# A change to a kernel

A Trainium2 kernel in raw Bass. Each change is traced through the code before it is run; then its result is given, and at the end why.

## The inputs

From the reference program:

~~~python
D_MODEL = 1024
BATCH = 1
SEQ = 512
DEPTH = 2
CHUNK = 64
Q_BLOCK = 128
EPS = 1e-6
NEG_INF = -1e30
MLA_HEADS = 8
QK_NOPE = 64
QK_ROPE = 32
V_HEAD = 64
Q_LORA = 256
KV_LORA = 128
ROPE_THETA = 10000.0
MLA_WIDTH = MLA_HEADS * V_HEAD
POOL_WINDOWS = (2, 4, 8, 16)
POOL_GROUPS = 4
POOL_GROUP_DIM = 64
POOL_WIDTH = POOL_GROUPS * POOL_GROUP_DIM
POOL_MAX_WIN = 16
SGU_BLOCK = 128
SGU_GROUPS = 4
SGU_GROUP_DIM = 64
SGU_WIDTH = SGU_GROUPS * SGU_GROUP_DIM
CONV_K = 3
CONV_WIDTH = 256
N_BRANCH = 4
D_FF = ((8 * D_MODEL + 3 * 256 - 1) // (3 * 256)) * 256
IN_SIZES = (Q_LORA, KV_LORA, QK_ROPE, POOL_WIDTH, SGU_WIDTH, SGU_WIDTH,
            CONV_WIDTH, CONV_WIDTH, CONV_WIDTH, N_BRANCH * D_MODEL)
IN_WIDTH = sum(IN_SIZES)
N_A = DEPTH // 2
N_B = DEPTH - N_A
LEFT_CHUNKS = 8
BAND = (LEFT_CHUNKS + 1) * CHUNK
PAD = LEFT_CHUNKS * CHUNK
D_RNN = D_MODEL
LRU_BLOCKS = 8
LRU_BW = D_RNN // LRU_BLOCKS
CONV_W = 4
LRU_C = 8.0
N_HEADS = 16
HEAD_DIM = D_MODEL // N_HEADS
def setup_inputs(seed=0):
    out = dict(first_inputs(seed))
    for name, value in second_inputs(seed + 1).items():
        if name != "x":
            out[name + "_2"] = value
    return out
def setup_inputs(seed=0):
    import zlib
    import numpy as np
    out = dict(_drawn_inputs(seed))
    spreads = {}
    factors = {'g_cq': 6.738,
     'g_ckv': 4.102,
     'a_norm_2': 4.298,
     'a_conv_b_2': 3.94,
     'a_b_gate_2': 8.0,
     'kv_norm_2': 8.0,
     'k_norm_2': 8.0,
     'b_norm_2': 8.0,
     'b_q_norm_2': 8.0,
     'b_rel_bias_2': 8.0}
    for name, (base, spread) in spreads.items():
        noise = np.random.default_rng([zlib.crc32(name.encode()), seed]).standard_normal(out[name].shape)
        drawn = base * np.exp(spread * noise) if base else spread * noise
        out[name] = __import__('jax').numpy.asarray(drawn.astype(out[name].dtype))
    for name, factor in factors.items():
        out[name] = (out[name] * factor).astype(out[name].dtype)
    return out
~~~

## The kernel

This version passes the check below. Parts that the changes do not touch are left out, as marked.

~~~python
import concourse.bass as bass
from concourse import mybir
from contextlib import ExitStack
F32 = mybir.dt.float32
F32R = mybir.dt.float32r
ALU = mybir.AluOpType
ACT = mybir.ActivationFunctionType
AX = mybir.AxisListType
P = 128
S = 512
D = 1024
DT = D // P
# ... lines 13 to 18 left out
UNIT = 8 * P
# ... lines 20 to 23 left out
WSLOTS = 4
# ... lines 25 to 80 left out
def build(nc, xT, w_all, vecs, cossin, win_fix, pool_w, sgu_wT, sgu_b, sgu_g, bias2, outT):
# ... lines 82 to 90 left out
    KB = 1024
    X = at("X", [P, DT, S], F32, room(16 * KB))
    w_hi = at("w_hi", [P, WSLOTS, UNIT], F32R, room(WSLOTS * 4 * KB))
    ow = room(WSLOTS * 4 * KB)
    w_raw = at("w_raw", [P, WSLOTS, UNIT], F32, ow)
    w_lo = at("w_lo", [P, WSLOTS, UNIT], F32R, ow)
# ... lines 97 to 173 left out
    with ctx:
# ... lines 175 to 178 left out
        w_hi_ready, w_lo_ready, w_used, unit_out = sem("w_hi_ready"), sem("w_lo_ready"), sem("w_used"), sem("unit_out")
        w_lo_half = sem("w_lo_half")
# ... lines 181 to 214 left out
        st_sum, st_hi, st_lo = sem("st_sum"), sem("st_hi"), sem("st_lo")
# ... lines 216 to 219 left out
        def f(ap):
            return ap.bitcast(F32)
# ... lines 222 to 281 left out
        def pair_unit(U0, i, w, j=0):
            return i * 16 + (U0 + 4 + 4 * w + j)
# ... lines 284 to 289 left out
        def up_unit(U0, j):
            return U0 + j if j < 4 else U0 + 4 * (j // 2) - 4 + j % 2
# ... lines 292 to 301 left out
        block = ctx.enter_context(nc.Block())
        @block.sync
        def _(eng):
            eng.dma_start(V[:], vecs).then_inc(consts_loaded, 16)
            eng.dma_start(w_raw[:, 0, :], w_all[0]).then_inc(w_loaded[0], 16)
            for k in range(DT):
                eng.dma_start(X[:, k, :], xT[k * P:(k + 1) * P, :]).then_inc(x_loaded[k], 16)
            for s in range(1, WSLOTS):
                eng.dma_start(w_raw[:, s, :], w_all[s]).then_inc(w_loaded[s], 16)
            eng.dma_start(CS[:], cossin).then_inc(tables_loaded, 16)
            eng.dma_start(winfix[:], win_fix).then_inc(tables_loaded, 16)
            with eng.Fori(1, NU // WSLOTS) as i:
                for s in range(WSLOTS):
                    eng.wait_ge(w_used, i * WSLOTS + (s - WSLOTS + 1))
                    eng.dma_start(w_raw[:, s, :], w_all[bass.ds(i * WSLOTS + s, 1)].rearrange("o p n -> (o p) n")).then_inc(w_loaded[s], 16)
            for k in range(DT):
                eng.wait_ge(x_done, XDONE["mlp1"] + k + 1)
                eng.dma_start(outT[k * P:(k + 1) * P, :], X[:, k, :]).then_inc(stored, 16)
            eng.wait_ge(stored, 16 * DT)
        @block.gpsimd
        def _(eng):
            made = [0]
            def make(ins):
                made[0] += 1
                ins.then_inc(consts_made, 1)
                eng.wait_ge(consts_made, made[0])
            make(eng.memset(ident[:], 0.0))
            make(eng.affine_select(out=ident[:], in_=ident[:], compare_op=ALU.not_equal, fill=1.0, base=0,
                                   pattern=[[-1, P]], channel_multiplier=1))
            make(eng.memset(ones[:], 1.0))
            make(eng.memset(ones64[:], 0.0))
            make(eng.memset(ones64[0:64, 0:64], 1.0))
            make(eng.memset(ones64[64:128, 64:128], 1.0))
            for rows, value, lo in ((Qh[96:128, :], 1.0, 0), (Kh[96:128, :], NEG, 64)):
                make(eng.memset(rows, value))
                make(eng.affine_select(out=rows, in_=rows, compare_op=ALU.is_ge, fill=0.0, base=-lo,
                                       pattern=[[1, S]], channel_multiplier=-P))
                make(eng.affine_select(out=rows, in_=rows, compare_op=ALU.is_ge, fill=0.0, base=lo + 63,
                                       pattern=[[-1, S]], channel_multiplier=P))
            def low(u, s):
                eng.wait_ge(w_hi_ready, u + 1)
                nc.gpsimd.tensor_tensor(w_lo[:, s, 0:UNIT // 2], w_raw[:, s, 0:UNIT // 2], f(w_hi[:, s, 0:UNIT // 2]),
                                        ALU.subtract).then_inc(w_lo_half, 1)
                nc.gpsimd.tensor_tensor(w_lo[:, s, UNIT // 2:UNIT], w_raw[:, s, UNIT // 2:UNIT], f(w_hi[:, s, UNIT // 2:UNIT]),
                                        ALU.subtract).then_inc(w_lo_ready, 1)
            def lows(a, b):
                first, last = -(-a // WSLOTS), b // WSLOTS
                for u in range(a, first * WSLOTS):
                    low(u, u % WSLOTS)
                with eng.Fori(first, last) as i:
                    for s in range(WSLOTS):
                        low(i * WSLOTS + s, s)
                for u in range(last * WSLOTS, b):
                    low(u, u % WSLOTS)
            def pooled(name):
                n, b, pb, t, on_pe = NORMS[name]
                eng.wait_ge(std_ready, n)
                for k in range(t - 1):
                    eng.wait_ge(sqp_ready, pb + k + 1)
                    if k == 0:
                        i = nc.gpsimd.tensor_copy(ACC[:], SQ[:, k % 2, :])
                    else:
                        eng.wait_ge(sq_pooled, pb + k)
                        i = nc.gpsimd.tensor_tensor(ACC[:], ACC[:], SQ[:, k % 2, :], ALU.add)
                    i.then_inc(sq_pooled, 1)
                eng.wait_ge(sq_pooled, pb + t - 1)
                eng.sem_inc(sq_pooled, 1)
# ... lines 369 to 379 stand in the diff
                        eng.wait_ge(st_hi, q * 3 + (m + 1))
                    nc.gpsimd.tensor_tensor(sums_of(E_lo, w, o), sums_of(E_raw, w, o), f(E_hi[:, w % 2, o:o + 1, :]),
                                            ALU.subtract).then_inc(st_lo if m else w_lo_ready, 1)
            def low_mlp(n, U0):
                def window(i, w):
                    low_pair(n, U0, i, w)
                    for j in (2, 3):
                        low(pair_unit(U0, i, w, j), (U0 + j) % WSLOTS)
                for w in range(PLAIN, 4):
                    window(0, w)
                with eng.Fori(1, QUARTERS - 1) as i:
                    for w in range(4):
                        window(i, w)
                window(QUARTERS - 1, 0)
                for u in range(U0 + 56, U0 + U_MLP):
                    low(u, u % WSLOTS)
            at = 0
            for name, u0 in DOUBLE:
                lows(at, u0 + 4)
                pooled(name)
                at = u0 + 4
            lows(at, UM0 + 4 + 4 * PLAIN)
            low_mlp(0, UM0)
            lows(UK, UO)
            low(UO, 0)
            low(UO + 1, 1)
            def widened(h):
                eng.wait_ge(inv_ready, h + 1)
                if h >= 2:
                    eng.wait_ge(t_done, 2 * H1 + h - 1)
                nc.gpsimd.tensor_copy(spread_inv[:, h % 2, :].rearrange("p (q c) -> p q c", c=64),
                                      st[:, h % 2, 12:16, None].to_broadcast([P, 4, 64])).then_inc(inv_wide, 1)
            widened(0)
            widened(1)
            for h in range(H2):
                if h + 2 < H2:
                    widened(h + 2)
                eng.wait_ge(hi_ready, SPLIT["att2"] + h + 1)
                nc.gpsimd.tensor_tensor(of_tiles(Y_lo, h // 2, h), scaled2(h), f(of_tiles(Y_hi, h // 2, h)), ALU.subtract).then_inc(lo_ready, 1)
                if h in (4, 7):
                    low(UO + 2 + (h > 4), 2 + (h > 4))
            lows(UO + 4, UM1 + 4 + 4 * PLAIN)
            low_mlp(1, UM1)
        @block.scalar
        def _(act):
            def split_weights(u, c):
                if isinstance(u, int) and u >= NU:
                    return
                act.wait_ge(w_loaded[c % WSLOTS], (u - (c % WSLOTS)) * (16 // WSLOTS) + 16)
                nc.scalar.activation(w_hi[:, c % WSLOTS, :], w_raw[:, c % WSLOTS, :], ACT.Copy).then_inc(w_hi_ready, 1)
            def tick(u, c=None):
                split_weights(u + AHEAD, (u if c is None else c) + AHEAD)
            def norm_tile(name, src, ready, k, split, dst):
                n, b, pb, t, on_pe = NORMS[name]
                if ready is x_loaded:
                    act.wait_ge(x_loaded[k], 16)
                else:
                    act.wait_ge(ready[0], ready[1] + k + 1)
                if on_pe:
                    nc.scalar.activation(dst(k), src(k), ACT.Copy, scale=v(name, k)).then_inc(hi_ready, 1)
                    if k >= 2:
                        act.wait_ge(sq_pooled, pb + k - 1)
                    nc.scalar.activation(SQ[:, k % 2, :], src(k), ACT.Square).then_inc(sqp_ready, 1)
                    return
                if b + k >= 2:
                    act.wait_ge(sq_added, b + k - 1)
                nc.scalar.activation(SQ[:, (b + k) % 2, :], src(k), ACT.Square).then_inc(sq_ready, 1)
                if split:
                    nc.scalar.activation(dst(k), src(k), ACT.Copy, scale=v(name, k)).then_inc(hi_ready, 1)
            def norm(name, src, ready, d, split=None, dst=None, meanwhile=None, by_token=False, after=None):
                n, b, pb, t, on_pe = NORMS[name]
                for k in range(t):
                    norm_tile(name, src, ready, k, split, dst)
# ... lines 453 to 748 left out
            gelu(7)
            for k in range(3, DT):
                lru_hi(k)
            def tokens_split(n, k):
                nc.scalar.activation(T_raw[:, 0:3:2, k, :], X[:, k, :].rearrange("p (h c) -> p h c", c=HS), ACT.Copy,
                                     scale=v(f"mlp{n}", k)).then_inc(t_raw, 1)
            for k in range(1, DT):
                tick(UAO + k)
                x_tile("mlp0", "a_out")(k - 1)
                if k <= 4:
                    tokens_split(0, k - 1)
            def mlp(n, U0):
                x_tile(f"mlp{n}", "b_out" if n else "a_out")(DT - 1)
                tick(U0)
                norm_root(f"mlp{n}", D)
                def hi_second(i, w):
                    u, c = pair_unit(U0, i, w), U0
                    act.wait_ge(*loads(u, c))
                    nc.scalar.activation(w_hi[:, c % WSLOTS, S:UNIT], w_raw[:, c % WSLOTS, S:UNIT], ACT.Copy).then_inc(w_hi_ready, 1)
                def hi_unit(i, w, j):
                    split_weights(pair_unit(U0, i, w, j), U0 + j)
                def hi_sum(i, w, o, m=1):
                    act.wait_ge(st_sum, pair_at(n, i, w) * 4 + (o + m))
                    nc.scalar.activation(E_hi[:, w % 2, o:o + m, :], sums_of(E_raw, w, o, m), ACT.Copy).then_inc(st_hi, 1)
                def copied(i, w, which):
                    q, u = pair_at(n, i, w), pair_unit(U0, i, w)
                    if which == COPY_G:
                        if not isinstance(q, int) or q:
                            act.wait_ge(st_lin, q * 2)
                        act.wait_ge(w_used, u + 1)
                    elif which == COPY_R1:
                        act.wait_ge(w_used, u + 2)
                    else:
                        act.wait_ge(st_mm, q * 4 + (1 if which == COPY_V else 2))
                    b = {COPY_G: BANK_G, COPY_V: BANK_V}.get(which, BANK_R)
                    nc.scalar.activation(cp[:, which, :], ps[:, b, 0:HS], ACT.Copy).then_inc(st_copy, 1)
                def squared(i, w, a):
                    act.wait_ge(st_lin, pair_at(n, i, w) * 2 + (a + 1))
                    nc.scalar.activation(XS[:, a, :], fb[:, a, :], ACT.Square).then_inc(src_ready, 1)
                    nc.scalar.activation(Y_hi[:, up_tile(w, 1 - a), :], fb[:, a, :], ACT.Square).then_inc(hi_ready, 1)
                def relu(j):
                    act.wait_ge(w_used, up_unit(U0, j) + 1)
                    nc.scalar.activation(fa[:, j % 2, :], ps[:, up_bank(U0, j), :], ACT.Relu).then_inc(f_act, 1)
                def up_hi(j):
                    act.wait_ge(src_ready, SRC[f"mlp{n}"] + j + 1)
                    nc.scalar.activation(Y_hi[:, j % 8, :], XS[:, j % 2, :], ACT.Copy).then_inc(hi_ready, 1)
                def window(i, w, last=False):
                    hi_unit(i, w, 3)
                    copied(i, w, COPY_G)
                    copied(i, w, COPY_R1)
                    copied(i, w, COPY_V)
                    if last:
                        hi_unit(i, w, 4)
                        hi_unit(i, w, 5)
                    else:
                        hi_second(i, w + 1)
                        hi_unit(i, w, 5)
                        hi_sum(i, w + 1, S1_)
                        hi_sum(i, w + 1, S2_)
                    copied(i, w, COPY_R2)
                    if not last:
                        hi_sum(i, w + 1, S4_, 2)
                    squared(i, w, 0)
                    hi_unit(i, w, 6)
                    squared(i, w, 1)
                def hi_tokens(*ts):
                    act.wait_ge(t_sum, n + 1)
# ... lines 816 to 826 stand in the diff
                tick(U0 + 8)
                hi_tokens(1)
                tick(U0 + 9)
                relu(6)
                up_hi(6)
                hi_second(0, PLAIN)
                hi_tokens(2)
                relu(7)
                up_hi(7)
                hi_unit(0, PLAIN, 1)
                hi_sum(0, PLAIN, S1_)
                hi_sum(0, PLAIN, S2_)
                hi_sum(0, PLAIN, S4_, 2)
                hi_unit(0, PLAIN, 2)
                for w in range(PLAIN, 4):
                    window(0, w)
                with act.Fori(1, QUARTERS - 1) as i:
                    for w in range(4):
                        window(i, w)
                window(QUARTERS - 1, 0, True)
                split_weights(U0 + 59, U0 + 59)
                relu(30)
                up_hi(30)
                split_weights(U0 + 60, U0 + 60)
                relu(31)
                up_hi(31)
                split_weights(U0 + 61, U0 + 61)
                split_weights(U0 + 62, U0 + 62)
                for k in range(7):
                    if n == 0:
                        x_tile("kv_norm", "mlp0")(k)
                    if k in (1, 3, 5):
                        split_weights(U0 + 63 + k // 2, U0 + 63 + k // 2)
            mlp(0, UM0)
            act.dma_start(rel_bias[:], bias2).then_inc(bias_loaded, 16)
            x_tile("kv_norm", "mlp0")(DT - 1)
            tick(UK)
            norm_root("kv_norm", D, by_token=True)
            def head_raw(i, u, b, dst, scale):
                act.wait_ge(w_used, u + 1)
                if i >= 2:
                    act.wait_ge(hn_mm, i - 1)
                nc.scalar.activation(SQ[:, i % 2, :], ps[:, b, :], ACT.Square)
                nc.scalar.activation(dst, ps[:, b, :], ACT.Copy, scale=scale).then_inc(hn_sq, 1)
            def head_root(i):
                act.wait_ge(hn_mean, i + 1)
                nc.scalar.activation(hn[:, 1, :], hn[:, 0, :], ACT.Sqrt).then_inc(hn_root, 1)
            def head_row(i):
                act.wait_ge(hn_inv, i + 1)
                if i:
                    act.wait_ge(hn_turned, i)
                nc.scalar.activation(XS[:, 0, :].rearrange("p (n d) -> p n d", d=HD2), hn[:, 2, :, None].to_broadcast([P, 8, HD2]), ACT.Copy).then_inc(hn_row, 1)
            act.wait_ge(sq_added, NORMS["mlp1"][1])
            for t in range(8):
                if t:
                    tick(UK + t)
                    head_root(t - 1)
                    head_row(t - 1)
                head_raw(t, UK + t, (UK + t) % 4, K1[:, t, :], 1.0)
            tick(UVV)
            head_root(7)
            head_row(7)
            for u in range(UVV + 1, UVV + 8):
                tick(u)
                if u >= UVV + 5:
                    for k in range(2 * (u - UVV - 5), 2 * (u - UVV - 5) + 2):
                        act.wait_ge(w_used, u)
# ... lines 894 to 917 left out
        def _(pe):
# ... lines 919 to 923 left out
            def unit(u, c, out, xh, xl, tiles, free, ready=None, squares=None, step=1, made=lo_ready, by_half=False):
                pe.wait_ge(w_lo_half if by_half else w_lo_ready, u + 1)
# ... lines 926 to 928 left out
                for k in range(tiles):
# ... lines 930 to 933 left out
                    if by_half and k == tiles // 2:
                        pe.wait_ge(w_lo_ready, u + 1)
                    m = three(out, w_hi[:, s, k * P:(k + 1) * P], w_lo[:, s, k * P:(k + 1) * P], xh(k), xl(k), k == 0, k == tiles - 1)
                m.then_inc(w_used, 1)
            def product(u, k, xh, xl):
                s = u % WSLOTS
                return three(ps[:, s, :], w_hi[:, s, k * P:(k + 1) * P], w_lo[:, s, k * P:(k + 1) * P], xh(k), xl(k), k == 0, k == DT - 1)
            def high_products(u, k, xh):
                s = u % WSLOTS
                MM(ps[:, s, :], w_hi[:, s, k * P:(k + 1) * P], xh(k), start=k == 0, stop=False)
                MM(ps[:, s, :], w_lo[:, s, k * P:(k + 1) * P], xh(k), start=False, stop=False)
            def low_product(u, k, xl):
                s = u % WSLOTS
                return MM(ps[:, s, :], w_hi[:, s, k * P:(k + 1) * P], xl(k), start=False, stop=k == DT - 1)
            def in_pairs(u0, xh, xl, made, ready):
                for u in (u0, u0 + 1):
                    pe.wait_ge(w_lo_ready, u + 1)
# ... lines 951 to 958 left out
            def together(u0, n, xh, xl, ready, summed, wide=5):
                for k in range(wide):
                    pe.wait_ge(hi_ready, ready + k + 1)
                    for u in range(u0, u0 + n):
                        if k == 0:
                            pe.wait_ge(w_lo_ready, u + 1)
# ... lines 965 to 982 left out
            def join_late(u0, n, xh, xl, ready, wide=5, late=1):
                last = u0 + n - 1
                pe.wait_ge(w_lo_ready, last)
                pe.wait_ge(unit_out, last - 4)
                for k in range(wide):
# ... lines 988 to 990 left out
                    if k == late:
                        pe.wait_ge(w_lo_ready, last + 1)
# ... lines 993 to 1094 left out
            def o_tile(k):
                s = UO % WSLOTS
                if k == 0:
                    pe.wait_ge(w_lo_ready, UO + 1)
                    pe.wait_ge(s_free, H2)
                pe.wait_ge(lo_ready, SPLIT["att2"] + 2 * (k + 1))
                return three(ps[:, s, :], w_hi[:, s, k * P:(k + 1) * P], w_lo[:, s, k * P:(k + 1) * P], Y_hi[:, k, :], Y_lo[:, k, :], k == 0, k == DT - 1)
# ... lines 1102 to 1122 left out
            def project(l, u, o, keys):
                pe.wait_ge(w_lo_ready, u + 1)
                s = u % WSLOTS
                for out, c, tiles in ((o, 0, (0, 1)), (o + 1, 2 * P, (2,)))[:1 + keys]:
                    if o:
                        freed(l, out)
                    for n, k in enumerate(tiles):
                        c0 = c + n * P
                        m = three(ps[:, bank(out), :], w_hi[:, s, c0:c0 + P], w_lo[:, s, c0:c0 + P], C_hi[:, k, :], C_lo[:, k, :], n == 0, n == len(tiles) - 1)
                    m.then_inc(w_used if c or not keys else part_mm, 1)
            def slot(l, h):
# ... lines 1134 to 1152 left out
                pe.wait_ge(w_lo_ready, u + 1)
                if h == 0:
                    pe.wait_ge(lo_ready, SPLIT[f"conv{l}"] + 2)
                for y in range(3):
                    freed(l, O["y"][y])
                    for n in range(2):
                        c0 = (2 * y + n) * P
                        m = three(ps[:, bank(O["y"][y]), :], w_hi[:, u % 4, c0:c0 + P], w_lo[:, u % 4, c0:c0 + P],
# ... lines 1161 to 1171 left out
            def attended(l):
                for q in range(U_YA):
                    u = first_units(l)["ya"] + q
                    pe.wait_ge(w_lo_ready, u + 1)
                    for e in range(2):
                        o = YA0 + 2 * q + e
                        freed(l, o)
                        for k in range(4):
# ... lines 1180 to 1182 left out
                            m = three(ps[:, bank(o), :], w_hi[:, u % 4, c0:c0 + P], w_lo[:, u % 4, c0:c0 + P], Y_hi[:, k, :], Y_lo[:, k, :], k == 0, k == 3)
# ... lines 1184 to 1188 left out
            for l in range(L1):
# ... lines 1190 to 1229 left out
                pe.wait_ge(w_lo_ready, u + 1)
                pe.wait_ge(out_free, N_OUT1 * l + 2)
                for i in range(4):
                    t = slice(i * P, (i + 1) * P)
                    o = ps[:, bank(2 + i), :]
                    MM(o, C_hi[:, 2, t], w_hi[:, u % 4, 0:S], start=True, stop=False)
                    MM(o, C_hi[:, 2, t], w_lo[:, u % 4, 0:S], start=False, stop=False)
                    m = MM(o, C_lo[:, 2, t], w_hi[:, u % 4, 0:S], start=False, stop=True)
# ... lines 1238 to 1264 left out
                else:
                    pe.wait_ge(gelu_in, n - 3)
                unit(U_GELU[n], U_GELU[n], ps[:, n % 4, :], Hh, Hl, 8, None)
            def gates(q):
                u = U_GATE[q // 2]
                pe.wait_ge(w_lo_ready, u + 1)
                if q:
                    pe.wait_ge(lru_sig, q)
                else:
                    pe.wait_ge(std_ready, NORMS["a_norm"][0] + 1)
                    pe.wait_ge(src_ready, SRC["rec"] + 4)
                for n in (2 * q, 2 * q + 1):
                    pe.wait_ge(lo_ready, SPLIT["rec"] + n + 1)
                    for e in range(2):
                        c0 = (2 * (n % 4) + e) * P
                        m = three(ps[:, 4 + 2 * (n % 2) + e, :], w_hi[:, u % 4, c0:c0 + P], w_lo[:, u % 4, c0:c0 + P], Y_hi[:, n, :], Y_lo[:, n, :], True, True)
                m.then_inc(w_used if q % 2 else lru_mm, 1)
            for k in (4, 5, 6):
                rec_unit(k)
            gates(0)
            rec_unit(7)
            gates(1)
            gelu_unit(0)
            gates(2)
            gelu_unit(1)
            gates(3)
            for n in range(2, DT):
                gelu_unit(n)
            join_late(UAO, 3, Yh, Yl, SPLIT["lru"])
            gemm(UAO + 3, DT - 3, Yh, Yl)
            def half_product(bank, wh, wl, xh, xl, fresh=True):
                for k in range(4):
                    c = slice(k * P, (k + 1) * P)
                    m = three(ps[:, bank, 0:HS], wh[:, c], wl[:, c], xh(k), xl(k), fresh and k == 0, k == 3, not fresh)
                return m
            def tokens(t):
                return (lambda k: T_hi[:, t, k, :]), (lambda k: T_lo[:, t, k, :])
            def half_of_h(k0, h):
                r = slice(h * HS, (h + 1) * HS)
                return (lambda k: H_hi[:, k0 + k, r]), (lambda k: H_lo[:, k0 + k, r])
            def mlp(n, U0):
                def slot_part(c, a):
                    s = c % WSLOTS
                    return w_hi[:, s, a * S:(a + 1) * S], w_lo[:, s, a * S:(a + 1) * S]
                def sum_part(w, o):
                    return E_hi[:, w % 2, o, :], sums_of(E_lo, w, o)[:, 0, :]
                def down(c, a, b, y0, start=True, stop=True):
                    wh, wl = slot_part(c, a)
                    for k in range(4):
                        r = slice(k * P, (k + 1) * P)
                        m = three(ps[:, b, :], wh[:, r], wl[:, r], Y_hi[:, y0 + k, :], Y_lo[:, y0 + k, :], start and k == 0, stop and k == 3)
                    return m
                def window(i, w, plain=False, first=False):
                    u, q = pair_unit(U0, i, w), pair_at(n, i, w)
                    c, y0 = U0, down_tile(w, 0)
                    later = not isinstance(q, int) or q > 0
                    def half_down(d):
                        j = 2 + d // 2
                        if d == 0:
                            pe.wait_ge(unit_out, u)
                            if w % 2 == 0:
                                pe.wait_ge(lo_ready, i * 8 + (SPLIT[f"mlp{n}"] + 4 + 2 * w))
                        pe.wait_ge(w_lo_ready if d % 2 else w_lo_half, u + j + 1)
                        down(c + j, d % 2, d, y0).then_inc(w_used if d % 2 else d_mm, 1)
                    if plain:
                        for j in range(2):
                            unit(u + j, c + j, ps[:, (BANK_Q, BANK_G)[j], :], Hh, Hl, 8, u - 2 if w else None)
# ... lines 1332 to 1348 stand in the diff
                    pe.wait_ge(w_lo_ready, u + 2)
                    if first:
                        pe.wait_ge(t_lo_v, 4 * n + 2)
                    half_product(BANK_V, *sum_part(w, S1_), *tokens(0)).then_inc(st_mm, 1)
                    half_down(0)
                    pe.wait_ge(st_lo, q * 3 + 1)
                    pe.wait_ge(st_copy, q * 4 + 2)
                    if first:
                        pe.wait_ge(t_lo_v, 4 * n + 3)
                    half_product(BANK_R, *sum_part(w, S2_), *tokens(1), fresh=False).then_inc(st_mm, 1)
                    pe.wait_ge(st_lo, q * 3 + 2)
                    pe.wait_ge(st_copy, q * 4 + 3)
                    half_product(BANK_V, *sum_part(w, S4_), *half_of_h(4, 1), fresh=False).then_inc(st_mm, 1)
                    half_down(1)
                    pe.wait_ge(st_lo, q * 3 + 3)
                    pe.wait_ge(st_copy, q * 4 + 4)
                    if first:
                        pe.wait_ge(t_lo_v, 4 * n + 4)
                    half_product(BANK_R, *sum_part(w, S3_), *tokens(2), fresh=False).then_inc(st_mm, 1)
                    half_down(2)
                    half_down(3)
                for j in range(4):
                    unit(U0 + j, U0 + j, ps[:, (U0 + j) % 4, :], Hh, Hl, 8, U0 + j - 3, None if j else SPLIT[f"mlp_in{n}"])
                    if j == 0:
                        norm(f"mlp{n}")
                for w in range(4):
                    window(0, w, plain=w < PLAIN, first=w == PLAIN)
                with pe.Fori(1, QUARTERS - 1) as i:
                    for w in range(4):
                        window(i, w)
                window(QUARTERS - 1, 0)
                u = U0 + 56
                for j in range(2):
                    unit(u + j, u + j, ps[:, (BANK_Q, BANK_G)[j], :], Hh, Hl, 8, u - 1)
                pe.wait_ge(unit_out, u)
                pe.wait_ge(w_lo_half, u + 3)
                down(u + 2, 0, 0, 0, stop=False)
                pe.wait_ge(w_lo_ready, u + 3)
                down(u + 2, 1, 1, 0, stop=False).then_inc(w_used, 1)
                pe.wait_ge(lo_ready, SPLIT[f"mlp{n}"] + 32)
                for c, banks in ((u + 3, (2, 3)), (u + 4, (BANK_Q, BANK_G)), (u + 5, (0, 1))):
                    if c == u + 4:
                        pe.wait_ge(unit_out, u + 2)
                    pe.wait_ge(w_lo_half, c + 1)
                    down(c, 0, banks[0], 4, start=c < u + 5).then_inc(d_mm, 1)
                    pe.wait_ge(w_lo_ready, c + 1)
                    down(c, 1, banks[1], 4, start=c < u + 5).then_inc(w_used, 1)
                unit(u + 6, u + 6, ps[:, 2, :], Yh, Yl, 8, u + 3)
                unit(u + 7, u + 7, ps[:, 3, :], Yh, Yl, 8, u + 4)
            mlp(0, UM0)
            def head_sums(i):
                pe.wait_ge(hn_sq, i + 1)
                if i:
                    pe.wait_ge(hn_mean, i)
                else:
                    pe.wait_ge(eps_ready, 1)
                for j in range(4):
                    m = MM(ps[:, 7, 2 * j:2 * j + 2], SQ[:, i % 2, j * P:(j + 1) * P], ones64[:, 0:P:HD2], start=True, stop=True)
                m.then_inc(hn_mm, 1)
            def head_turn(i):
                pe.wait_ge(hn_row, i + 1)
                if i:
                    pe.wait_ge(hn_done, i)
                for j in range(4):
                    m = nc.tensor.transpose(ps[:, 6, j * P:(j + 1) * P], XS[:, 0, j * P:(j + 1) * P], ident[:])
                m.then_inc(hn_turned, 1)
            def between(i, at=4):
                def one(k):
                    if k == at:
                        if i % 8 >= 2:
                            head_turn(i - 2)
# ... lines 1420 to 1433 left out
            for half in range(2):
                for q in range(4):
                    u = UVV + 4 * half + q
                    pe.wait_ge(w_lo_ready, u + 1)
# ... lines 1438 to 1442 left out
                    for k in range(2):
                        wh, wl = w_hi[:, u % 4, k * S:(k + 1) * S], w_lo[:, u % 4, k * S:(k + 1) * S]
# ... lines 1445 to 1479 left out
        def _(dve):
# ... lines 1481 to 1501 left out
            def lo_gain(split, k, src, gain, hi, lo):
                dve.wait_ge(hi_ready, SPLIT[split] + k + 1)
                VE.scalar_tensor_tensor(lo, src, gain, f(hi), ALU.mult, ALU.subtract).then_inc(lo_ready, 1)
# ... lines 1505 to 1660 left out
            def attended(l):
                def low(m):
                    dve.wait_ge(merged_hi, l * DT + m + 1)
                    VE.tensor_tensor(M_lo[:, m, :], XS[:, m % 2, :], f(M_hi[:, m, :]), ALU.subtract).then_inc(merged_lo, 1)
# ... lines 1665 to 1679 left out
            def lo_of(split, k, dst, src, hi):
                dve.wait_ge(hi_ready, SPLIT[split] + k + 1)
                VE.tensor_tensor(dst, src, f(hi), ALU.subtract).then_inc(lo_ready, 1)
                dve.wait_ge(lo_ready, SPLIT[split] + k + 1)
            dve.wait_ge(consts_loaded, 16)
            for l in range(L1):
# ... lines 1686 to 1720 left out
                for q, W in ((0, SA), (1, SB)):
                    r = slice(64 * q, 64 * q + 64)
                    link(VE.tensor_tensor(W[r, :, 16:32], W[r, :, 16:32], winfix[r, :, :], ALU.mult))
                    for t in range(2):
                        link(VE.scalar_tensor_tensor(W[r, t, 16:528], W[r, t, 16:528], V[r, VCOL["inv_win"] + t:VCOL["inv_win"] + t + 1],
                                                     A[r, 4 + t, :], ALU.mult, ALU.subtract))
# ... lines 1727 to 1742 left out
                for t in range(2):
                    dve.wait_ge(hi_ready, SPLIT[f"pool{l}"] + t + 1)
                    for q in range(2):
                        r = slice(64 * q, 64 * q + 64)
                        i = VE.scalar_tensor_tensor(Y_lo[r, 4 + t, :], ps[r, POOL_BANK[2 * t + q], :], V[r, VCOL[f"pool_scale{l}"] + t:VCOL[f"pool_scale{l}"] + t + 1],
                                                    f(Y_hi[r, 4 + t, :]), ALU.mult, ALU.subtract)
# ... lines 1749 to 1781 left out
                def ffn(size, u0, i, off, lk, last=False):
# ... lines 1783 to 1785 left out
                    for j in range(size):
# ... lines 1787 to 1798 left out
                        VE.tensor_tensor(Y_lo[:, j, :], XS[:, j % 2, :], f(Y_hi[:, j, :]), ALU.subtract).then_inc(lo_ready, 1)
# ... lines 1800 to 1919 left out
            gelu_out(7)
            for n in range(3, DT):
                product(n)
            lru_lo(7)
            def add_to_x(u, k, name):
                dve.wait_ge(w_used, u + 1)
                VE.tensor_tensor(X[:, k, :], X[:, k, :], ps[:, u % 4, :], ALU.add).then_inc(x_done, 1)
                dve.wait_ge(x_done, XDONE[name] + k + 1)
                dve.sem_inc(unit_out, 1)
            def token_sums(n, k):
                g1, g2 = v(f"mlp{n}", k), v(f"mlp{n}", k + 4)
                early_, late = X[:, k + 4, 0:HS], X[:, k + 4, HS:S]
                dve.wait_ge(t_raw, 4 * n + k + 1)
                link(VE.scalar_tensor_tensor(T_raw[:, 0, k, :], X[:, k, HS:S], g1, T_raw[:, 0, k, :], ALU.mult, ALU.subtract))
                VE.scalar_tensor_tensor(T_raw[:, 2, k, :], late, g2, T_raw[:, 2, k, :], ALU.mult, ALU.subtract)
                link(VE.scalar_tensor_tensor(T_raw[:, 1, k, :], late, g2, T_raw[:, 0, k, :], ALU.mult, ALU.subtract))
                i = VE.scalar_tensor_tensor(T_raw[:, 3, k, :], early_, g2, T_raw[:, 1, k, :], ALU.mult, ALU.subtract)
                if k == 3:
                    i.then_inc(t_sum, 1)
            for k in range(8):
                add_to_x(UAO + k, k, "a_out")
                add_squares("mlp0", k)
                x_lo("mlp_in0", "mlp0", k)
            def mlp(n, U0):
                def low_tokens(t, h):
                    dve.wait_ge(t_hi, 4 * n + h)
                    VE.tensor_tensor(T_lo[:, t, :, :], T_raw[:, t, :, :], f(T_hi[:, t, :, :]), ALU.subtract).then_inc(t_lo_v, 1)
                def up(j):
                    dve.wait_ge(f_act, L1 * FT + UPS * n + (j if j < UPS - 2 else j + UPS - 32) + 1)
                    dve.sem_inc(unit_out, 1)
                    k0 = SPLIT[f"mlp{n}"] + j + 1
                    link(VE.tensor_tensor(fb[:, 0, :], fa[:, j % 2, :], RS[:], ALU.mult))
                    VE.tensor_tensor(XS[:, j % 2, :], fb[:, 0, :], fb[:, 0, :], ALU.mult).then_inc(src_ready, 1)
                    dve.wait_ge(src_ready, SRC[f"mlp{n}"] + j + 1)
                    dve.wait_ge(hi_ready, k0)
                    VE.tensor_tensor(Y_lo[:, j % 8, :], XS[:, j % 2, :], f(Y_hi[:, j % 8, :]), ALU.subtract).then_inc(lo_ready, 1)
                    dve.wait_ge(lo_ready, k0)
                def weight_sum(i, w, o):
                    q, c = pair_at(n, i, w), U0
                    second, first = c % WSLOTS, (c + 1) % WSLOTS
                    a21, a22 = w_raw[:, second, None, 0:S], w_raw[:, second, None, S:UNIT]
                    a11, a12 = w_raw[:, first, None, 0:S], w_raw[:, first, None, S:UNIT]
                    s1, s2 = sums_of(E_raw, w, S1_), sums_of(E_raw, w, S2_)
                    if o == S1_:
                        if not isinstance(q, int) or q >= 2:
                            dve.wait_ge(st_mm, q * 4 - 4)
                        dve.wait_ge(*loads(pair_unit(U0, i, w), c))
                        x = VE.tensor_tensor(s1, a21, a22, ALU.add)
                    elif o == S2_:
                        dve.wait_ge(*loads(pair_unit(U0, i, w, 1), c + 1))
                        dve.wait_ge(st_sum, q * 4 + 1)
                        x = VE.tensor_tensor(s2, s1, a11, ALU.subtract)
                    elif o == S4_:
                        dve.wait_ge(st_sum, q * 4 + 2)
                        x = VE.tensor_tensor(sums_of(E_raw, w, S4_), a12, s2, ALU.subtract)
                    else:
                        x = VE.tensor_tensor(sums_of(E_raw, w, S3_), a11, a21, ALU.subtract)
                    x.then_inc(st_sum, 1)
                def c11(i, w):
                    dve.wait_ge(st_copy, pair_at(n, i, w) * 4 + 2)
                    VE.tensor_tensor(fa[:, 0, 0:HS], ps[:, BANK_Q, 0:HS], cp[:, COPY_R1, :], ALU.add).then_inc(st_c, 1)
                def c12(i, w):
                    q = pair_at(n, i, w)
                    dve.wait_ge(st_copy, q * 4 + 4)
                    dve.wait_ge(st_mm, q * 4 + 3)
                    VE.tensor_tensor(fa[:, 0, HS:S], ps[:, BANK_V, 0:HS], cp[:, COPY_R2, :], ALU.add).then_inc(st_c, 1)
                def c2(i, w):
# ... lines 1987 to 1995 stand in the diff
                def low(i, w, a):
                    k = up_tile(w, 1 - a)
                    dve.wait_ge(hi_ready, i * 8 + (SPLIT[f"mlp{n}"] + 4 + 2 * w + a + 1))
                    VE.tensor_tensor(Y_lo[:, k, :], XS[:, a, :], f(Y_hi[:, k, :]), ALU.subtract).then_inc(lo_ready, 1)
                def down(i, w, d):
                    m = 4 * (w % 2) + d
                    if d % 2:
                        dve.wait_ge(w_used, pair_unit(U0, i, w, 2 + d // 2) + 1)
                    else:
                        dve.wait_ge(d_mm, down_half(n, i, w, d))
                    VE.tensor_tensor(X[:, m, :], X[:, m, :], ps[:, d, :], ALU.add).then_inc(unit_out if d % 2 else d_out, 1)
                def downs_end(i, w):
                    dve.wait_ge(d_out, half_out(n, i, w, 0))
                    down(i, w, 2)
                    down(i, w, 3)
                    dve.wait_ge(d_out, half_out(n, i, w, 2))
                    dve.wait_ge(unit_out, pair_unit(U0, i, w, 4))
                def window(i, w, last=False):
                    c11(i, w)
                    if not last:
                        weight_sum(i, w + 1, S1_)
                        weight_sum(i, w + 1, S2_)
                    down(i, w, 0)
                    if not last:
                        weight_sum(i, w + 1, S4_)
                        weight_sum(i, w + 1, S3_)
                    c12(i, w)
                    linear(i, w, 0)
                    down(i, w, 1)
                    low(i, w, 0)
                    c2(i, w)
                    linear(i, w, 1)
                    dve.wait_ge(d_out, half_out(n, i, w, 0))
                    down(i, w, 2)
                    low(i, w, 1)
                    down(i, w, 3)
                    dve.wait_ge(d_out, half_out(n, i, w, 2))
                    dve.wait_ge(unit_out, pair_unit(U0, i, w, 4))
                link(root(f"mlp{n}", RS[:]))
                up(0)
                token_sums(n, 0)
                up(1)
                token_sums(n, 1)
                up(2)
                up(3)
                token_sums(n, 2)
                up(4)
                token_sums(n, 3)
                up(5)
                down(0, 0, 0)
                down(0, 0, 1)
                low_tokens(3, 1)
                downs_end(0, 0)
                low_tokens(0, 2)
                up(6)
                weight_sum(0, PLAIN, S1_)
                low_tokens(1, 3)
                up(7)
                for o in (S2_, S4_, S3_):
                    weight_sum(0, PLAIN, o)
                down(0, 1, 0)
                down(0, 1, 1)
                low_tokens(2, 4)
                downs_end(0, 1)
                for w in range(PLAIN, 4):
                    window(0, w)
                with dve.Fori(1, QUARTERS - 1) as i:
# ... lines 2063 to 2120 left out
            for q in range(4):
                hs = slice(4 * q, 4 * q + 4)
                link(VE.tensor_tensor(rel_bias[:, hs, :], rel_bias[:, hs, :], far[:, hs, None].to_broadcast([P, 4, 2 * P]), ALU.subtract))
# ... lines 2124 to 2157 left out
def lay_out(inp):
# ... lines 2159 to 2165 left out
    def unit(parts):
        u = np.zeros((P, UNIT), np.float32)
# ... lines 2168 to 2216 left out
    def mlp(l):
        up, down = inp["w_up_2"][l], inp["w_down_2"][l]
        def downs(e, ms):
# ... lines 2220 to 2223 left out
        for e in range(1, STAGES):
            for h in range(2):
                for j in range(2):
                    unit(column(up, cols((4 * e + 2 * h + j) * P)))
                downs(e - 1, (4 * h, 4 * h + 2)[:1 if e == STAGES - 1 and h else 2])
        downs(STAGES - 1, (0, 2, 4))
# ... lines 2230 to 2287 left out
~~~

## The check

Each version is built for the chip and then run in the instruction-level simulator with its race detector on. The run must end, and the outputs must be finite and agree with the reference within bounds. A version can fail by a data race, a semaphore race, a deadlock, NaN or inf, wrong values, a read of memory that it has not written, or a refusal by the build. The simulator fills memory that was never written with NaN and refuses most reads of bytes that still belong to an earlier tile.

## Change 1, to the kernel above

~~~diff
--- before.py
+++ after.py
@@ -369,11 +369,13 @@
             def low_pair(n, U0, i, w):
                 u, q, c = pair_unit(U0, i, w), pair_at(n, i, w), U0 + 4 + 4 * w
                 s2, s1 = c % WSLOTS, (c + 1) % WSLOTS
+                eng.wait_ge(w_hi_ready, u + 1)
+                eng.wait_ge(st_sum, q * 4 + 1)
+                nc.gpsimd.tensor_tensor(w_lo[:, s2, S:UNIT], w_raw[:, s2, S:UNIT], f(w_hi[:, s2, S:UNIT]), ALU.subtract).then_inc(w_lo_half, 1)
                 eng.wait_ge(w_hi_ready, u + 2)
                 eng.wait_ge(st_sum, q * 4 + 3)
                 nc.gpsimd.tensor_tensor(w_lo[:, s1, S:UNIT], w_raw[:, s1, S:UNIT], f(w_hi[:, s1, S:UNIT]), ALU.subtract).then_inc(w_lo_half, 1)
                 eng.wait_ge(st_sum, q * 4 + 4)
-                nc.gpsimd.tensor_tensor(w_lo[:, s2, S:UNIT], w_raw[:, s2, S:UNIT], f(w_hi[:, s2, S:UNIT]), ALU.subtract).then_inc(w_lo_half, 1)
                 nc.gpsimd.tensor_tensor(w_lo[:, s1, 0:S], w_raw[:, s1, 0:S], f(w_hi[:, s1, 0:S]), ALU.subtract).then_inc(w_lo_ready, 1)
                 for m, o in enumerate((S1_, S2_, S4_, S3_)):
                     if m < 3:
@@ -816,11 +818,9 @@
                     for t in ts:
                         nc.scalar.activation(T_hi[:, t, :, :], T_raw[:, t, :, :], ACT.Copy).then_inc(t_hi, 1)
                 for j in range(6):
-                    if j:
-                        tick(up_unit(U0, j))
                     relu(j)
+                    tick(U0 + j + 1)
                     up_hi(j)
-                tick(U0 + 6)
                 hi_tokens(3)
                 tick(U0 + 7)
                 hi_tokens(0)
@@ -1332,17 +1332,16 @@
                         for d in range(4):
                             half_down(d)
                         return
-                    pe.wait_ge(w_lo_half, u + 1)
+                    pe.wait_ge(w_lo_half, u + 2)
                     if first:
                         pe.wait_ge(unit_out, u - 2)
                     if later:
                         pe.wait_ge(st_c, q * 2)
                     half_product(BANK_Q, *slot_part(c + 1, 1), *half_of_h(4, 0))
-                    pe.wait_ge(w_lo_half, u + 2)
+                    pe.wait_ge(w_lo_ready, u + 1)
                     if first:
                         pe.wait_ge(t_lo_v, 4 * n + 1)
                     half_product(BANK_G, *slot_part(c, 1), *tokens(3)).then_inc(w_used, 1)
-                    pe.wait_ge(w_lo_ready, u + 1)
                     if later:
                         pe.wait_ge(st_lin, q * 2)
                     half_product(BANK_R, *slot_part(c + 1, 0), *half_of_h(0, 0)).then_inc(w_used, 1)
@@ -1987,9 +1986,9 @@
                     dve.wait_ge(st_mm, pair_at(n, i, w) * 4 + 4)
                     VE.tensor_tensor(fa[:, 1, HS:S], ps[:, BANK_R, 0:HS], cp[:, COPY_V, :], ALU.add).then_inc(unit_out, 1)
                     VE.tensor_tensor(fa[:, 1, 0:HS], ps[:, BANK_R, 0:HS], cp[:, COPY_G, :], ALU.add).then_inc(unit_out, 1)
-                def linear(i, w, a, downs=1):
+                def linear(i, w, a):
                     if a:
-                        dve.wait_ge(unit_out, pair_unit(U0, i, w, 2 + downs))
+                        dve.wait_ge(unit_out, pair_unit(U0, i, w, 3))
                     else:
                         dve.wait_ge(st_c, pair_at(n, i, w) * 2 + 2)
                     VE.scalar_tensor_tensor(fb[:, a, :], fa[:, a, :], 0.0, RS[:], ALU.max, ALU.mult).then_inc(st_lin, 1)
~~~

### Trace

1. The hunks, in order.
- Pool `low_pair`: the subtract into `w_lo[:, s2, S:UNIT]` moves first, behind `w_hi_ready >= u+1` and `st_sum >= 4q+1`. It touches the `w_lo`/`w_raw` slots and `w_lo_half`.
- ACT `mlp`: `tick(U0+j+1)` now sits between `relu(j)` and `up_hi(j)`. It touches `w_hi`, `w_loaded` and `w_hi_ready`.
- PE `window`: BANK_Q waits `w_lo_half >= u+2`, and BANK_G waits `w_lo_ready >= u+1`.
- DVE `linear`: the parameter `downs` is removed and the constant becomes 3.

2. Does the early Pool write destroy raw weights still needed? `w_raw` and `w_lo` share offset `ow`, so the write overwrites `a22 = w_raw[second, S:UNIT]`. Its readers are `hi_second` and the S1_ sum `tensor_tensor(s1, a21, a22)`. S2_ reads s1 and a11, S4_ reads a12 and s2, S3_ reads a11 and a21. S1_ increments `st_sum` to 4q+1, which is the new wait. `hi_second` increments `w_hi_ready` to u+1, also waited. The half `a21` (0:S of the slot) is not written by this instruction, so S3_ may run beside it. Closed.

3. The other slot. `w_lo[s1, S:UNIT]` replaces a12 behind `st_sum >= 4q+3` (S4_ done). `w_lo[s1, 0:S]` replaces a11 behind `4q+4` (S3_ done). Both waits survive.

4. The increments of `w_lo_half` are now u+1 for s2 and u+2 for s1, previously the reverse. BANK_Q uses `slot_part(c + 1, 1)`, which is s1; its wait is now u+2, the matching count. BANK_G uses `slot_part(c, 1)`, which is s2 and was counted at u+1, before the u+2 PE has already seen. `half_down` asks for `u+j+1` with j=2,3, counted by later `low` calls. The total per pair is still two. All these increments come from the Pool queue, each with a fixed place in the count. The subtracts are elementwise on the same partitions, so no Q7 core needs another core's bytes, which is the case the Trainium skill's GPSIMD page warns about.

5. BANK_G's increment frees the second slot: `w_used` becomes u+1, and sync loads unit u+4 there when `w_used >= (u+4)-3`. Could that load overwrite a21 before S3_ reads it? `w_lo_half >= u+2` now follows only `st_sum >= 4q+3`, so that wait alone would allow it. The new `pe.wait_ge(w_lo_ready, u + 1)` precedes BANK_G. That count comes from `w_lo[s1, 0:S]`, behind `st_sum >= 4q+4`, after S3_. So the load follows S3_. BANK_R then reads `w_lo[s1, 0:S]` under the same count, so removing its later wait loses nothing.

6. Can the new waits form a cycle? Pool asks `w_hi_ready` u+1, `st_sum` 4q+1, `w_hi_ready` u+2, `st_sum` 4q+3, then 4q+4. ACT issues `hi_second`, then `hi_unit(i,w,5)`, then the sum copies. DVE's S1_ waits for loads and `st_mm >= 4q-4`, two windows back, and none of the four sums waits for this pair's Pool work. Before the change BANK_G already depended on S3_ through Pool. For first pair q=0, a middle pair, and the last, the added waits are implied by later ones in the same list. No cycle.

7. ACT ticks, one mlp. Old order: ticks U0+1 to U0+5 before `relu(1..5)`, then U0+6; `up_unit` gives U0+j for j up to 5. The new order issues U0+1 to U0+6, the same six once each, so `w_hi_ready` counts match. The constant AHEAD is not printed, but `tick(U0+9)` followed by `hi_second(0, PLAIN)` at U0+12, with two plain windows, implies 2. At j=0 unit U0+3 is split; its load needs `w_used >= U0`. At j=3 unit U0+6 needs U0+3; at j=5 unit U0+8 needs U0+5. `relu(j)` has just waited for U0+j+1, so the tick cannot hang on work behind `up_hi(j)`. Slot reuse is guarded by `w_loaded`, which follows `w_used`.

8. Buffers `fa` and SQ-like scratch: `relu(j)` still follows `up_hi(j-1)`, which waits `src_ready` after DVE read `fa[(j-1)%2]`. That order is unchanged, so `fa[j%2]` is safe.

9. PSUM: BANK_Q keeps `st_c >= 2q`, BANK_R keeps `st_lin >= 2q`, and the first window keeps `unit_out` and `t_lo_v`. No matmul moves past another.

10. `linear`: 2 + 1 = 3, the old default. Printed callers pass three arguments. Lines 2063 to 2120 are left out; `window` itself handles `last` and passes no fourth argument.

11. Weighing: no fault found. The riskiest access is the early overwrite of the s2 slot with its DMA refill, closed by `st_sum >= 4q+1` and by `pe.wait_ge(w_lo_ready, u + 1)` before BANK_G. The layout of `sums_of` and the omitted callers leave a small doubt. The forecast is a pass.

Verdict before the run: it passes the check (chance of passing: 90 in 100).

### Result

The version passed the check. It also gave the right result on a Trainium2 chip.

## Why change 1 passed

A near version failed with a data race:

~~~text
RaceCondition: Single-core race (core 0)
WRITE(E_lo0_99) without proper synchronization with prior op READ(E_raw0_96) which is DVE instruction #1154, but this WRITE is only synchronized with DVE instructions through #1152.
Prior Instruction I-21194 : DVE TensorTensor wait:S[st_sum]>=1 out=[dt.float32@E_raw0_96_set+512:[[2048, 128], [1, 512]]] in=[dt.float32@E_raw0_96_set:[[2048, 128], [1, 512]], dt.float32@w_raw_51_set+1024:[[4096, 128], [1, 512]]] op=AluOpType.subtract  update:S[st_sum]++1
[cut]
~~~

From that version to this one:

~~~diff
--- before.py
+++ after.py
@@ -373,4 +373,9 @@
                 eng.wait_ge(st_sum, q * 4 + 1)
                 nc.gpsimd.tensor_tensor(w_lo[:, s2, S:UNIT], w_raw[:, s2, S:UNIT], f(w_hi[:, s2, S:UNIT]), ALU.subtract).then_inc(w_lo_half, 1)
+                eng.wait_ge(w_hi_ready, u + 2)
+                eng.wait_ge(st_sum, q * 4 + 3)
+                nc.gpsimd.tensor_tensor(w_lo[:, s1, S:UNIT], w_raw[:, s1, S:UNIT], f(w_hi[:, s1, S:UNIT]), ALU.subtract).then_inc(w_lo_half, 1)
+                eng.wait_ge(st_sum, q * 4 + 4)
+                nc.gpsimd.tensor_tensor(w_lo[:, s1, 0:S], w_raw[:, s1, 0:S], f(w_hi[:, s1, 0:S]), ALU.subtract).then_inc(w_lo_ready, 1)
                 for m, o in enumerate((S1_, S2_, S4_, S3_)):
                     if m < 3:
@@ -378,10 +383,4 @@
                     nc.gpsimd.tensor_tensor(sums_of(E_lo, w, o), sums_of(E_raw, w, o), f(E_hi[:, w % 2, o:o + 1, :]),
                                             ALU.subtract).then_inc(st_lo if m else w_lo_ready, 1)
-                    if m == 0:
-                        eng.wait_ge(w_hi_ready, u + 2)
-                        eng.wait_ge(st_sum, q * 4 + 3)
-                        nc.gpsimd.tensor_tensor(w_lo[:, s1, S:UNIT], w_raw[:, s1, S:UNIT], f(w_hi[:, s1, S:UNIT]), ALU.subtract).then_inc(w_lo_half, 1)
-                        eng.wait_ge(st_sum, q * 4 + 4)
-                        nc.gpsimd.tensor_tensor(w_lo[:, s1, 0:S], w_raw[:, s1, 0:S], f(w_hi[:, s1, 0:S]), ALU.subtract).then_inc(w_lo_ready, 1)
             def low_mlp(n, U0):
                 def window(i, w):
@@ -1340,11 +1339,12 @@
                         pe.wait_ge(st_c, q * 2)
                     half_product(BANK_Q, *slot_part(c + 1, 1), *half_of_h(4, 0))
+                    pe.wait_ge(w_lo_ready, u + 1)
                     if first:
                         pe.wait_ge(t_lo_v, 4 * n + 1)
                     half_product(BANK_G, *slot_part(c, 1), *tokens(3)).then_inc(w_used, 1)
-                    pe.wait_ge(w_lo_ready, u + 2)
                     if later:
                         pe.wait_ge(st_lin, q * 2)
                     half_product(BANK_R, *slot_part(c + 1, 0), *half_of_h(0, 0)).then_inc(w_used, 1)
+                    pe.wait_ge(w_lo_ready, u + 2)
                     if first:
                         pe.wait_ge(t_lo_v, 4 * n + 2)
~~~

The change pulls the s2 subtract forward in `low_pair`, and like its neighbours it overwrites raw data that DVE may still need. The E sums carry the same risk. The message names a WRITE to `E_lo` against DVE's READ of `E_raw`, so the two overlap. The reported read is S2_, `VE.tensor_tensor(s2, s1, a11, ALU.subtract)`, which reads s1.

In the near version the loop's m=0 write to `sums_of(E_lo, w, o)` came after `eng.wait_ge(st_sum, q * 4 + 1)`. The `st_hi` wait adds the ACT copy of S1_ and what ACT had waited for by then, which does not include S2_. S2_ counts 4q+2, so nothing ordered it.

Here hunks 1 and 2 put the s1 subtracts before the loop, so `eng.wait_ge(st_sum, q * 4 + 4)` precedes every E_lo write. That is the order the original kernel had. Hunk 3 renumbers PE: BANK_R's operand counts u+1, BANK_V's u+2.

Hunk 3 also places `pe.wait_ge(w_lo_ready, u + 1)` before BANK_G. Without it, BANK_G's `w_used` could release the refill of the s2 slot while S3_ reads a21. The near version likely had this race too; no message names it.

The rule, from code and message: a write over a shared buffer must be ordered after its last reader on each engine, for example by a wait on that reader's count or on a count that follows it.

The trace in hindsight. The forecast was right. Steps 2, 3 and 5 carry it: `st_sum` at 4q+1, 4q+3 and 4q+4 guards the three raw halves, and `w_lo_ready` u+1 guards the refill of s2. Recounted, these hold.

The gap is the E_lo write over E_raw, where the near version failed; the trace only left "The layout of `sums_of`" as a doubt in step 11. The message shows the overlap, and the kept 4q+4 wait settles it. Step 7 inferred AHEAD and two plain windows from printed calls, and step 10 rested partly on left-out callers; the pass contradicts neither.

To carry over. When moving subtracts that overwrite their raw input, list every later reader of each raw buffer, sums of sums included, and check that the wait before each overwrite counts the last of them.
